# A change to a kernel

A Trainium2 kernel in raw Bass. Each change is traced through the code before it is run; then its result is given, and at the end why.

## The inputs

From the reference program:

~~~python
D_MODEL = 1024
BATCH = 1
SEQ = 512
DEPTH = 1
CHUNK = 64
N_META = 16
CONV_WIDTH = D_MODEL // 2
CONV_K = 3
SB_HEADS = 8
SB_HEAD_DIM = 64
SB_WIDTH = SB_HEADS * SB_HEAD_DIM
Q_BLOCK = 128
PEER_HEADS = 8
PEER_N_KEYS = 128
PEER_N_EXPERTS = PEER_N_KEYS * PEER_N_KEYS
PEER_TOPK = 16
PEER_KEY_DIM = 256
PEER_HALF = PEER_KEY_DIM // 2
PEER_TOKEN_BLOCK = 128
IN_WIDTH = 3 * CONV_WIDTH + 3 * SB_WIDTH + 2 * D_MODEL
EPS = 1e-6
kernel_name = "hybrid_conv_stickbreak_peer_block"
_drawn_inputs = setup_inputs
def setup_inputs(seed: int = 0) -> dict:
    key = jax.random.key(seed)
    ks = jax.random.split(key, 14)
    d = D_MODEL
    f32 = jnp.float32
    return {
        "x": jax.random.normal(ks[0], (BATCH, SEQ, d), f32),
        "meta": jax.random.normal(ks[1], (N_META, d), f32),
        "norm1_g": 1.0 + 0.05 * jax.random.normal(ks[2], (d,), f32),
        "w_in": jax.random.normal(ks[3], (d, IN_WIDTH), f32) * d ** -0.5,
        "conv_w": jax.random.normal(ks[4], (CONV_K, CONV_WIDTH), f32) * CONV_K ** -0.5,
        "w_branch_a": jax.random.normal(ks[5], (CONV_WIDTH, d), f32) * CONV_WIDTH ** -0.5,
        "w_branch_b": jax.random.normal(ks[6], (SB_WIDTH, d), f32) * SB_WIDTH ** -0.5,
        "w_out": jax.random.normal(ks[7], (d, d), f32) * d ** -0.5,
        "norm2_g": 1.0 + 0.05 * jax.random.normal(ks[8], (d,), f32),
        "peer_w_q": jax.random.normal(ks[9], (d, PEER_HEADS * PEER_KEY_DIM), f32) * d ** -0.5,
        "peer_subkeys": jax.random.normal(ks[10], (PEER_HEADS, 2, PEER_N_KEYS, PEER_HALF), f32) * PEER_HALF ** -0.5,
        "peer_u": jax.random.normal(ks[11], (PEER_N_EXPERTS, d), f32) * d ** -0.5,
        "peer_v": jax.random.normal(ks[12], (PEER_N_EXPERTS, d), f32) * 0.5,
        "final_g": 1.0 + 0.05 * jax.random.normal(ks[13], (d,), f32),
    }
def setup_inputs(seed=0):
    import zlib
    import numpy as np
    out = dict(_drawn_inputs(seed))
    spreads = {}
    factors = {}
    for name, (base, spread) in spreads.items():
        noise = np.random.default_rng([zlib.crc32(name.encode()), seed]).standard_normal(out[name].shape)
        drawn = base * np.exp(spread * noise) if base else spread * noise
        out[name] = __import__('jax').numpy.asarray(drawn.astype(out[name].dtype))
    for name, factor in factors.items():
        out[name] = (out[name] * factor).astype(out[name].dtype)
    return out
~~~

## The kernel

This version passes the check below. Parts that the changes do not touch are left out, as marked.

~~~python
from contextlib import ExitStack, contextmanager
import concourse.bass as bass
from concourse import mybir
F32 = mybir.dt.float32
U32 = mybir.dt.uint32
ALU = mybir.AluOpType
ACT = mybir.ActivationFunctionType
AX_X = mybir.AxisListType.X
P = 128
D = 1024
DC = D // P
SEQ = 512
TILES = SEQ // P
META = 16
PAD = P - META
CONV = 512
CC = CONV // P
PAIRS = 4
HEADS = 8
TOPK = 16
SEL = HEADS * TOPK
EPS = 1e-6
NEG = -3.0e38
GELU_A = 0.044715
GELU_B = 1.5957691216057308
UNIT_C, UNIT_G, UNIT_Q = 12, 16, 8
WR = 4
TURN_C, TURN_G, TURN_Q = UNIT_C // WR, UNIT_G // WR, UNIT_Q // WR
GROUP = (TILES - 1) * P
SB_HEADS = 8
BATCH = 4
NBATCH = SEL // BATCH
RING = 2 * BATCH
WOVEN = 28
EARLY = NBATCH - WOVEN
BY_DVE = {b: 2 for b in range(EARLY, EARLY + 4 + 8)}
class Chain:
    def __init__(self, eng, sem):
        self.eng, self.sem, self.base, self.k = eng, sem, 0, 0
    def link(self, ins):
        self.k += 1
        ins.then_inc(self.sem, 1)
        self.eng.wait_ge(self.sem, self.base + self.k)
    @contextmanager
    def loop(self, count, per):
        first = self.base + self.k
        with self.eng.Fori(0, count) as i:
            self.base, self.k = first + i * per, 0
            yield i
            assert self.k == per, f"{self.k} links in the loop's body"
        self.base, self.k = first + count * per, 0
def hybrid_block(nc, xT, x, g1, cw, g2, gf, sk, weights, table, out):
    with ExitStack() as ctx:
        def sb(name, shape, dt=F32):
            return ctx.enter_context(nc.sbuf_tensor(name, shape, dt))
        def sem(name):
            return ctx.enter_context(nc.semaphore(name))
# ... lines 58 to 64 left out
        g1_sb = sb("g1_sb", [P, DC])
        cw_sb = sb("cw_sb", [P, CC, 3])
# ... lines 67 to 81 left out
        sg = sb("sg", [P, 4 * P])
        mixT = sb("mixT", [P, 2, P])
        x1 = sb("x1", [P, 2, D])
# ... lines 85 to 102 left out
        idx = sb("idx", [P, 2, SEL], U32)
        gate = sb("gate", [P, 2, SEL])
        rows = sb("rows", [P, RING, 2 * D])
        stage_idx = sb("stage_idx", [P, 2, BATCH], U32)
        act = sb("act", [P, 2, BATCH])
        g_arg = sb("g_arg", [P, 2, BATCH])
        g_exp = sb("g_exp", [P, 2, BATCH])
        coef = sb("coef", [P, 2, BATCH])
        diag = sb("diag", [P, RING, P])
        pf = ctx.enter_context(nc.psum_tensor("pf", [P, 4, 512], F32))
        px = ctx.enter_context(nc.psum_tensor("px", [P, D], F32))
        py = ctx.enter_context(nc.psum_tensor("py", [P, D], F32))
        s_const = sem("s_const")
        s_masks = sem("s_masks")
        s_fill = sem("s_fill")
        w_in = [sem(f"w_in{i}") for i in range(WR)]
        x_in = sem("x_in")
        res_in = sem("res_in")
        sq_ready = sem("sq_ready")
        ssum_mm = sem("ssum_mm")
        rstd_ready = sem("rstd_ready")
        h_ready = sem("h_ready")
        c_mm = sem("c_mm")
        c_ev = sem("c_ev")
        cs_used = sem("cs_used")
        conv_done = sem("conv_done")
# ... lines 129 to 136 left out
        o_ev = sem("o_ev")
        gate_mm = sem("gate_mm")
        ge_ready = sem("ge_ready")
        br_mm = sem("br_mm")
        mix_ready = sem("mix_ready")
        x1_mm = sem("x1_mm")
        rs2_ready = sem("rs2_ready")
        h2_ready = sem("h2_ready")
# ... lines 145 to 166 left out
        def width(g):
            return P + META if g == 0 else GROUP
        def tokens(g):
            return P if g == 0 else GROUP
        def lo(g):
            return PAD if g == 0 else 0
        def col(f):
            return 0 if f == 0 else P * (f - 1)
        def h_tile(f):
            return hT[:, :, P:2 * P] if f == 0 else hT[:, :, col(f):col(f) + P]
        def first_turn(f):
            return (TURN_C + TURN_G + TURN_Q) * f if f < 2 else 2 * TURN_C + (TURN_G + TURN_Q) * f
        def gate_turn(f):
            return first_turn(f) + (TURN_C if f < 2 else 0)
        def by_dve(n):
            return BY_DVE.get(n, 0) if isinstance(n, int) else 0
        def by_dve_before(n):
            return sum(k for b, k in BY_DVE.items() if not isinstance(n, int) or b < n)
        def two_banks(u):
            b = 2 * (u % 2) if u < 6 else 0
            return pf[:, b:b + 2, :]
        acc = h2[:, 1, :]
        h2T = cs[:].rearrange("p a b n -> p (a b n)")[:, 0:D].rearrange("p (c n) -> p c n", c=DC)
        def logit_banks(f, h):
            e = h % 2
            return pf[:, 2 + e, :] if f < 2 else pf[:, 2 * e:2 * e + 2, :].rearrange("p b n -> p (b n)")
        w_unit = [wring[:, s, :].rearrange("p (c n) -> p c n", c=DC) for s in range(WR)]
        w_out_unit = wring[:, 3, :].rearrange("p (c n) -> p c n", c=2)
        def weave(chain, f, batch, before, after, links):
            peer = f > 0
            first = EARLY if f == 1 else 0
            per = links["batch"] * peer
            def step(phase, b, u, *args):
                before.get(phase, nothing)(f, *args)
                if peer:
                    batch(f - 1, first + b, u)
                after.get(phase, nothing)(f, *args)
            if f < 2:
                if f == 0:
                    before.get("head", nothing)(0)
                    after.get("head", nothing)(0)
                for b, units in enumerate(((0,), (1,), (2, 3), (4, 5))):
                    step("proj", b, b % 2, units)
                at, batches, units = 4, SB_HEADS, 6
            else:
                step("plain", 0, 0)
                at, batches, units = 1, SB_HEADS + 2, 0
            for n in range(SB_HEADS + 2):
                more = (6 + n,) if n < units else ()
                stages = [(h,) if 0 <= h < SB_HEADS else () for h in (n, n - 1, n - 2)]
                for phase, part in (("values", stages[2]), ("logits", stages[0]), ("proj", more)):
                    before.get(phase, nothing)(f, part)
                if peer and n < batches:
                    batch(f - 1, first + at + n, (at + n) % 2)
                for phase, part in (("values", stages[2]), ("sums", stages[1]), ("logits", stages[0]),
                                    ("weights", stages[1]), ("proj", more)):
                    after.get(phase, nothing)(f, part)
            at += batches
            before.get("prime", nothing)(f)
            with chain.loop(4, links["gates"] + 2 * per) as i:
                step("gates", at + 2 * i, at % 2, i)
                step("out", at + 1 + 2 * i, (at + 1) % 2, i)
            if f < 2:
                before.get("norm", nothing)(f)
                after.get("norm", nothing)(f)
            else:
                step("norm", 19, 1)
            if peer:
                with chain.loop(2, 4 * (links["topk"] + per)) as i:
                    for s in range(4):
                        step("topk", 20 + 4 * i + s, s % 2, 4 * i + s, s, i)
            else:
                for s in range(4):
                    step("topk", 0, 0, s, s, 0)
                before.get("head", nothing)(1)
                after.get("head", nothing)(1)
                before.get("start", nothing)(0)
                for s in range(4):
                    before.get("topk", nothing)(0, 4 + s, s, 1)
                    batch(0, s, s % 2)
                    after.get("topk", nothing)(0, 4 + s, s, 1)
        def tail(chain, j, batch, links):
            first = {0: NBATCH, TILES - 1: 0}.get(j, WOVEN)
            if first < NBATCH:
                with chain.loop((NBATCH - first) // 2, 2 * links["batch"]) as i:
                    for u in range(2):
                        batch(j, first + 2 * i + u, u)
        def program(chain, batch, before, after, links):
            weave(chain, 0, batch, before, after, links)
            for j in range(TILES):
                if j > 0:
                    before.get("start", nothing)(j)
                if j < TILES - 1:
                    weave(chain, j + 1, batch, before, after, links)
                tail(chain, j, batch, links)
                after.get("tile", nothing)(j)
        def nothing(*_):
            pass
        block = ctx.enter_context(nc.Block())
        @block.sync
        def _(sp_q):
            sp_q.dma_start(hT[:, :, PAD:2 * P], xT[:, :, 0:P + META]).then_inc(x_in, 16)
            sp_q.dma_start(g1_sb[:], g1).then_inc(s_const, 16)
            sp_q.dma_start(cw_sb[:], cw).then_inc(s_const, 16)
            for s in range(WR):
                sp_q.dma_start(wring[:, s, :], weights[s]).then_inc(w_in[s], 16)
            sp_q.dma_start(g2_b[:], g2.partition_broadcast(P)).then_inc(s_const, 16)
            sp_q.dma_start(gf_b[:], gf.partition_broadcast(P)).then_inc(s_const, 16)
            sp_q.dma_start(sk_sb[:], sk).then_inc(s_const, 16)
            def turn(unit, free):
                for s, (done, count) in enumerate(free):
                    sp_q.wait_ge(done, count)
                    src = weights[unit + s] if isinstance(unit, int) else \
                        weights[bass.ds(unit + s, 1)].rearrange("o p n -> (o p) n")
                    sp_q.dma_start(wring[:, s, :], src).then_inc(w_in[s], 16)
            for f in range(TILES):
                heads = [(q_mm, HEADS * f - WR + s + 1) for s in range(WR)]
                if f < 2:
                    if f > 0:
                        turn(0, heads)
                    with sp_q.Fori(1, TURN_C) as t:
                        turn(WR * t, [(c_mm, UNIT_C * f - WR + s + 1 + t * WR) for s in range(WR)])
                    turn(UNIT_C, [(c_mm, UNIT_C * f + UNIT_C - WR + s + 1) for s in range(WR)])
                else:
                    turn(UNIT_C, heads)
                with sp_q.Fori(1, TURN_G + 1) as t:
                    n = t + 4 * f
                    turn(UNIT_C + WR * t, [(gate_mm, n), (gate_mm, n), (br_mm, n), (x1_mm, n)])
                turn(UNIT_C + UNIT_G + WR, [(q_mm, HEADS * f + s + 1) for s in range(WR)])
        @block.gpsimd
        def _(pool):
            pool.wait_ge(s_fill, 1)
            nc.gpsimd.affine_select(out=ident[:], in_=ones[:], compare_op=ALU.is_equal, fill=0.0, base=0,
                                    pattern=[[-1, P]], channel_multiplier=1)
            nc.gpsimd.affine_select(out=neg_tri[:], in_=neg_ones[:], compare_op=ALU.is_ge, fill=0.0, base=0,
                                    pattern=[[-1, P]], channel_multiplier=1)
            nc.gpsimd.affine_select(out=past[:], in_=ones[:], compare_op=ALU.is_gt, fill=0.0, base=0,
                                    pattern=[[1, P]], channel_multiplier=-1)
            nc.gpsimd.iota(iota16[:], pattern=[[1, TOPK]], base=0, channel_multiplier=0,
                           allow_small_or_imprecise_dtypes=True).then_inc(s_masks, 1)
            def gather(j, b, u):
                n = NBATCH * j + b
                for s in range(BATCH):
                    slot = BATCH * u + s
                    if not (isinstance(n, int) and n < 2):
                        pool.wait_ge(v_done, BATCH * n - RING + s + 1)
                        pool.nop(nofuse=True)
                    nc.gpsimd.tensor_copy(stage_idx[:, u, s:s + 1], idx[:, j % 2, bass.ds(BATCH * b + s, 1)]).then_inc(st_idx, 1)
                    pool.wait_ge(st_idx, BATCH * n + s + 1)
                    pool.nop(nofuse=True)
                    nc.gpsimd.indirect_dma_start(
                        out=rows[:, slot, :], out_offset=None, in_=table,
                        in_offset=bass.IndirectOffsetOnAxis(ap=stage_idx[:, u, s:s + 1], axis=0),
                    ).then_inc(row_in[slot], 16)
            per_head = TOPK // BATCH
            def head_rows(j, h):
                pool.wait_ge(idx_ready, HEADS * j + h + 1)
                for b in range(per_head):
                    gather(j, per_head * h + b, b % 2)
            for j in range(TILES):
                if j == 0:
                    head_rows(0, 0)
                with pool.Fori(1 if j == 0 else 0, HEADS) as h:
                    head_rows(j, h)
        @block.scalar
        def _(eng):
            chain = Chain(eng, act_self)
            link = chain.link
            def activation(*a, **k):
                return nc.scalar.activation(*a, **k)
            def copy(o, i):
                return activation(o, i, ACT.Copy)
            def rsqrt_mean(dst, tmp, src):
                link(activation(tmp, src, ACT.Ln, scale=1.0 / D, bias=eps[:]))
                return activation(dst, tmp, ACT.Exp, scale=-0.5)
            def square(g):
                n = width(g)
                if g == 0:
                    eng.wait_ge(s_fill, 2)
                eng.wait_ge(x_in, 16 * (g + 1))
                for r in range(4):
                    if r >= 2:
                        eng.wait_ge(ssum_mm, 4 * g + r - 1)
                    dst = (h2 if r % 2 else x1)[:, 1, 0:2 * n].rearrange("p (c n) -> p c n", c=2)
                    activation(dst, hT[:, 2 * r:2 * r + 2, lo(g):lo(g) + n], ACT.Square).then_inc(sq_ready, 1)
            def head_scale(g):
                n = width(g)
                eng.wait_ge(ssum_mm, 4 * (g + 1))
                rsqrt_mean(rstd[:, 0:n], rstd[:, 0:n], pf[:, 0, 0:n]).then_inc(rstd_ready, 1)
                load_residual(g)
            def load_residual(f):
                if f >= 2:
                    eng.wait_ge(out_stored, 16 * (f - 1))
                eng.dma_start(x1[:, f % 2, :], x[P * f:P * (f + 1), :]).then_inc(res_in, 16)
            def proj(g, units):
                for u in units:
                    proj_unit(g, u)
            def proj_unit(g, u):
                n, t = width(g), tokens(g)
                bank = two_banks(u)
                new = bank[:, :, 0:n]
                eng.wait_ge(c_mm, UNIT_C * g + u + 1)
                if u < 2:
                    at = PAD if g == 0 else 2 * P
# ... lines 371 to 381 left out
                else:
# ... lines 383 to 386 left out
                    ins = copy(cs[:, u % 2, :, 0:n], new)
                ins.then_inc(c_ev, 1)
            def attn(f, heads):
                nk = f + 2
                if f >= 2 and 0 in heads:
                    load_residual(f)
                for h in heads:
                    s = sp[:, h % 2, 0:nk * P]
                    eng.wait_ge(z_mm, SB_HEADS * f + h + 1)
                    link(activation(s, logit_banks(f, h)[:, 0:nk * P], ACT.Abs))
                    link(activation(s, s, ACT.Exp, scale=-1.0))
                    activation(s, s, ACT.Ln, bias=1.0).then_inc(ln_ready, 1)
            def weights_of(f, heads):
                nk = f + 2
                for h in heads:
                    e = h % 2
                    last = sp[:, e, (nk - 1) * P:nk * P]
                    eng.wait_ge(mn_ready, SB_HEADS * f + h + 1)
                    activation(sp[:, e, 0:(nk - 1) * P], logit_banks(f, h)[:, 0:(nk - 1) * P], ACT.Exp)
                    activation(last, last, ACT.Exp).then_inc(ex_ready, 1)
            def attended(f, heads):
                for h in heads:
                    r = slice(64 * (h % 2), 64 * (h % 2) + 64)
                    eng.wait_ge(o_mm, SB_HEADS * f + h + 1)
                    copy(oT[r, h // 2, :], px[r, 0:P]).then_inc(o_ev, 1)
            def gates(f, d):
                eng.wait_ge(gate_mm, 4 * f + d + 1)
                link(activation(sg[:], pf[:, 0, :], ACT.Exp, scale=-1.0))
                link(activation(sg[:], sg[:], ACT.Ln, bias=1.0))
                activation(sg[:], sg[:], ACT.Exp, scale=-1.0).then_inc(ge_ready, 1)
            def norm(f):
                eng.wait_ge(x1_mm, 4 * (f + 1))
                copy(x1[:, f % 2, :], px[:])
                link(activation(h2[:, f % 2, :], px[:], ACT.Square, accum_out=ss2[:, 0:1]))
                rsqrt_mean(rs2[:, 0:1], ss2[:, 0:1], ss2[:, 0:1]).then_inc(rs2_ready, 1)
                if f == 0:
                    at = META + P
                    eng.dma_start(hT[:], xT[:, :, at:at + GROUP]).then_inc(x_in, 16)
            def transposed(f):
                eng.wait_ge(tr_mm, f + 1)
                eng.wait_ge(conv_done, 2 * min(f + 1, 2))
                copy(h2T, pf[:, 0:2, :].rearrange("p b (c n) -> p (b c) n", n=P)).then_inc(h2T_ready, 1)
            def query(f, h, s, i):
                eng.wait_ge(q_mm, HEADS * f + h + 1)
                copy(qh[:], pf[:, 2, 0:256]).then_inc(qh_ready, 1)
            def softmax(f, h, s, i):
                n = HEADS * f + h + 1
                eng.wait_ge(nm_ready, n)
                activation(esc[:], score[:], ACT.Exp, bias=nmax[:], accum_out=esum[:, 0:1]).then_inc(es_ready, 1)
            def batch(j, b, u):
                n = NBATCH * j + b
                eng.wait_ge(arg_ready, n + 1)
                activation(g_exp[:, u, :], g_arg[:, u, :], ACT.Exp, scale=-GELU_B).then_inc(gexp_ready, 1)
                eng.wait_ge(coef_ready, n + 1)
                if not (isinstance(n, int) and n < 2):
                    eng.wait_ge(v_done, BATCH * n - BATCH)
                for s in range(BATCH - by_dve(n)):
                    activation(diag[:, BATCH * u + s, :], ident[:], ACT.Copy,
                               scale=coef[:, u, s:s + 1]).then_inc(diag_ready, 1)
            def end_tile(j):
                eng.wait_ge(v_done, SEL * (j + 1))
                link(activation(h2[:, j % 2, :], py[:], ACT.Square, accum_out=ss2[:, 1:2]))
                rsqrt_mean(rs2[:, 1:2], ss2[:, 1:2], ss2[:, 1:2]).then_inc(rs3_ready, 1)
                eng.wait_ge(out_ready, j + 1)
                eng.dma_start(out[P * j:P * (j + 1), :], x1[:, j % 2, :]).then_inc(out_stored, 16)
            nc.scalar.preload_act_table_set("natural_log_exp_and_others")
            eng.wait_ge(s_masks, 1)
# ... lines 454 to 456 left out
                           "norm": transposed, "topk": softmax, "tile": end_tile},
# ... lines 458 to 460 left out
        def _(eng):
            chain = Chain(eng, dve_self)
            link = chain.link
            dve = nc.vector
            def head(g):
                n = width(g)
                eng.wait_ge(rstd_ready, g + 1)
                for c in range(DC):
                    h = hT[:, c, lo(g):lo(g) + n]
                    ins = dve.scalar_tensor_tensor(out=h, in0=h, scalar=g1_sb[:, c:c + 1], in1=rstd[:, 0:n],
                                                   op0=ALU.mult, op1=ALU.mult)
                ins.then_inc(h_ready, 1)
            def proj(g, units):
                for u in units:
                    if 6 <= u < 10:
                        convolve(g, u, u - 6)
                    elif u >= 10:
                        times_b(g, u, 2 * (u - 10))
            def convolve(g, u, i):
                n, t = width(g), tokens(g)
                off = n - t
                eng.wait_ge(c_ev, UNIT_C * g + u + 1)
                dve.tensor_copy(cu[:, 0:2], carry[:, i, :])
                dve.tensor_tensor(cu[:, 2:2 + n], cs[:, u % 2, 0, 0:n], cs[:, u % 2, 1, 0:n], ALU.mult).then_inc(cs_used, 1)
                eng.wait_ge(cs_used, 4 * g + i + 1)
                y = yaT[:, i, 0:t]
# ... lines 487 to 491 left out
            def times_b(g, u, i):
                n, t = width(g), tokens(g)
                eng.wait_ge(c_ev, UNIT_C * g + u + 1)
                y = yaT[:, i:i + 2, 0:t]
                dve.tensor_tensor(y, y, cs[:, u % 2, :, n - t:n], ALU.mult).then_inc(conv_done, 1)
            def attn(f, heads):
                nk = f + 2
                for h in heads:
                    s = sp[:, h % 2, 0:nk * P]
                    eng.wait_ge(ln_ready, SB_HEADS * f + h + 1)
                    link(dve.scalar_tensor_tensor(out=s, in0=logit_banks(f, h)[:, 0:nk * P], scalar=0.0, in1=s,
                                                  op0=ALU.max, op1=ALU.add))
                    dve.tensor_tensor(diagonal(f, h), diagonal(f, h), past[:], ALU.mult).then_inc(sp_ready, 1)
            def diagonal(f, h):
                return sp[:, h % 2, (f + 1) * P:(f + 2) * P]
            def sums(f, heads):
                for h in heads:
                    eng.wait_ge(tri_mm, SB_HEADS * f + h + 1)
                    dve.tensor_scalar(diagonal(f, h), logit_banks(f, h)[:, (f + 1) * P:(f + 2) * P], 0.0, None,
                                      ALU.min).then_inc(mn_ready, 1)
            def weights_of(f, heads):
                for h in heads:
                    eng.wait_ge(ex_ready, SB_HEADS * f + h + 1)
                    dve.tensor_tensor(diagonal(f, h), diagonal(f, h), past[:], ALU.mult).then_inc(at_ready, 1)
            def gates(f, d):
                n = 4 * f + d + 1
                eng.wait_ge(ge_ready, n)
                eng.wait_ge(br_mm, n)
                link(dve.tensor_tensor(sg[:], sg[:], pf[:, 1, :], ALU.mult))
                s4 = sg[:].rearrange("p (k g n) -> p k g n", k=2, g=2)
                dve.tensor_tensor(mixT[:], s4[:, :, 0, :], s4[:, :, 1, :], ALU.add).then_inc(mix_ready, 1)
            def norm(f):
                eng.wait_ge(rs2_ready, f + 1)
                if f == 0:
                    eng.wait_ge(s_const, 16 * 5)
                dve.scalar_tensor_tensor(out=h2[:, f % 2, :], in0=px[:], scalar=rs2[:, 0:1], in1=g2_b[:],
                                         op0=ALU.mult, op1=ALU.mult).then_inc(h2_ready, 1)
            def topk(f, h, s, i):
                n = HEADS * f + h + 1
                eng.wait_ge(sc_mm, n)
                eng.nop(nofuse=True)
                sc = pf[:, 3, 0:256].rearrange("p (t n) -> p t n", t=2)
                dve.max(tops[:, 0, 0:8], sc[:, 0, :])
                link(dve.max(tops[:, 1, 0:8], sc[:, 1, :]))
                eng.nop(nofuse=True)
                for t in range(2):
                    dve.max_index(topi[:, t, 0:8], tops[:, t, 0:8], sc[:, t, :])
                for t in range(2):
                    ins = dve.match_replace(rest[:, t, :], tops[:, t, 0:8], sc[:, t, :], NEG)
                ins.then_inc(sc_used, 1)
                eng.wait_ge(sc_used, n)
                eng.nop(nofuse=True)
                dve.max(tops[:, 0, 8:16], rest[:, 0, :])
                link(dve.max(tops[:, 1, 8:16], rest[:, 1, :]))
                eng.nop(nofuse=True)
                for t in range(2):
                    dve.max_index(topi[:, t, 8:16], tops[:, t, 8:16], rest[:, t, :])
                link(dve.tensor_tensor(cand[:].rearrange("p (a b) -> p a b", a=TOPK),
                                       tops[:, 0, :].unsqueeze(2).broadcast_to([P, TOPK, TOPK]),
                                       tops[:, 1, :].unsqueeze(1).broadcast_to([P, TOPK, TOPK]), ALU.add))
                dve.tensor_copy(topf[:], topi[:])
                link(dve.max(score[:, 0:8], cand[:]))
                dve.tensor_scalar(nmax[:], score[:, 0:1], -1.0, None, ALU.mult)
                dve.max_index(ci[:, 0:8], score[:, 0:8], cand[:])
                link(dve.match_replace(cand2[:], score[:, 0:8], cand[:], NEG))
                eng.nop(nofuse=True)
                dve.max(score[:, 8:16], cand2[:]).then_inc(nm_ready, 1)
                eng.wait_ge(nm_ready, n)
                eng.nop(nofuse=True)
                link(dve.max_index(ci[:, 8:16], score[:, 8:16], cand2[:]))
                dve.tensor_scalar(cab[:, 0, :], ci[:], 4, None, ALU.logical_shift_right)
                link(dve.tensor_scalar(cab[:, 1, :], ci[:], TOPK - 1, None, ALU.bitwise_and))
                link(dve.tensor_tensor(hit[:].rearrange("p t k j -> p (t k) j"),
                                       cab[:].rearrange("p t k -> p (t k)").unsqueeze(2).broadcast_to([P, 2 * TOPK, TOPK]),
                                       iota16[:].unsqueeze(1).broadcast_to([P, 2 * TOPK, TOPK]), ALU.is_equal))
                for t in range(2):
                    ins = dve.tensor_tensor(hit[:, t], hit[:, t], topf[:, t, :].unsqueeze(1).broadcast_to([P, TOPK, TOPK]), ALU.mult)
                link(ins)
                link(dve.tensor_reduce(picked[:], hit[:], AX_X, ALU.add))
                eng.wait_ge(es_ready, n)
                link(dve.reciprocal(esum[:, 1:2], esum[:, 0:1]))
                dve.tensor_scalar(gate[:, f % 2, bass.ds(TOPK * h, TOPK)], esc[:], esum[:, 1:2], None, ALU.mult)
                dve.scalar_tensor_tensor(out=idx[:, f % 2, bass.ds(TOPK * h, TOPK)], in0=picked[:, 0, :], scalar=128.0,
                                         in1=picked[:, 1, :], op0=ALU.mult, op1=ALU.add).then_inc(idx_ready, 1)
            def batch(j, b, u):
                n = NBATCH * j + b
                turn = (NBATCH // 2) * j + (b - u) // 2 if isinstance(b, int) else None
                for s in range(BATCH):
                    slot = BATCH * u + s
                    eng.wait_ge(row_in[slot], 16 * (turn + 1) if turn is not None else 8 * (n - u) + 16)
                    ins = dve.tensor_tensor_reduce(out=rows[:, slot, 0:D], in0=rows[:, slot, 0:D], in1=h2[:, j % 2, :],
                                                   scale=1.0, scalar=0.0, op0=ALU.mult, op1=ALU.add,
                                                   accum_out=act[:, u, s:s + 1])
                link(ins)
                a, arg, co = act[:, u, :], g_arg[:, u, :], coef[:, u, :]
                dve.tensor_tensor(co, a, gate[:, j % 2, bass.ds(BATCH * b, BATCH)], ALU.mult)
                link(dve.tensor_tensor(arg, a, a, ALU.mult))
                link(dve.tensor_scalar(arg, arg, GELU_A, 1.0, ALU.mult, ALU.add))
                dve.tensor_tensor(arg, arg, a, ALU.mult).then_inc(arg_ready, 1)
                eng.wait_ge(gexp_ready, n + 1)
                link(dve.tensor_scalar(a, g_exp[:, u, :], 1.0, None, ALU.add))
                link(dve.reciprocal(a, a))
                dve.tensor_tensor(co, co, a, ALU.mult).then_inc(coef_ready, 1)
                for i in range(by_dve(n)):
                    s, k = BATCH - by_dve(n) + i, by_dve_before(n) + i
                    row = rows[:, BATCH * u + s, D:2 * D]
                    if i == 0:
                        eng.wait_ge(coef_ready, n + 1)
                    if k == 0:
                        dve.tensor_scalar(acc, row, coef[:, u, s:s + 1], None, ALU.mult).then_inc(acc_done, 1)
                    else:
                        eng.wait_ge(acc_done, k)
                        dve.scalar_tensor_tensor(out=acc, in0=row, scalar=coef[:, u, s:s + 1], in1=acc,
                                                 op0=ALU.mult, op1=ALU.add).then_inc(acc_done, 1)
            def end_tile(j):
                eng.wait_ge(rs3_ready, j + 1)
                dve.scalar_tensor_tensor(out=x1[:, j % 2, :], in0=py[:], scalar=rs2[:, 1:2], in1=gf_b[:],
                                         op0=ALU.mult, op1=ALU.mult).then_inc(out_ready, 1)
            dve.memset(neg_ones[:], -1.0)
            dve.memset(ones[:], 1.0).then_inc(s_fill, 1)
            dve.memset(eps[:], EPS)
            dve.memset(hT[:, :, 0:PAD], 0.0)
            dve.memset(kT[:, :, 0:PAD], 0.0)
            dve.memset(carry[:], 0.0).then_inc(s_fill, 1)
            eng.wait_ge(s_fill, 2)
            eng.wait_ge(s_masks, 1)
            eng.wait_ge(s_const, 16 * 5)
            program(chain, batch,
                    before={"norm": norm},
                    after={"head": head, "proj": proj, "logits": attn, "sums": sums, "weights": weights_of, "gates": gates, "topk": topk, "tile": end_tile},
                    links={"batch": 5, "gates": 1, "topk": 11})
        @block.tensor
        def _(eng):
            chain = Chain(eng, None)
            mm = nc.tensor.matmul
            def weight(slot, turn):
                eng.wait_ge(w_in[slot], 16 * (turn + 1))
            def head(g):
                n = width(g)
                for r in range(4):
                    eng.wait_ge(sq_ready, 4 * g + r + 1)
                    for c in range(2):
                        ins = mm(pf[:, 0, 0:n], ones[:], (h2 if r % 2 else x1)[:, 1, c * n:(c + 1) * n],
                                 start=(r == 0 and c == 0), stop=(r == 3 and c == 1))
                    ins.then_inc(ssum_mm, 1)
            def proj(g, units):
                for u in units:
                    proj_unit(g, u)
            def proj_unit(g, u):
                n = width(g)
                slot = u % WR
                w = w_unit[slot]
                if u == 0:
                    eng.wait_ge(h_ready, g + 1)
                    if g > 0:
                        eng.wait_ge(sc_used, HEADS)
                if u >= 2:
                    eng.wait_ge(c_ev, UNIT_C * g + (u if u > 6 else u - 1))
                weight(slot, first_turn(g) + u // WR)
                if u in (2, 3):
# ... lines 652 to 660 left out
                ins.then_inc(c_mm, 1)
            def logits(f, heads):
                nk = f + 2
                for h in heads:
                    e = h % 2
                    r = slice(64 * e, 64 * e + 64)
                    if h < 2:
                        eng.wait_ge(c_ev, 6 + UNIT_C * min(f, 1))
                    for m in range(nk):
                        ins = mm(logit_banks(f, h)[:, m * P:(m + 1) * P], kT[r, h // 2, m * P:(m + 1) * P],
                                 qT[r, h // 2, col(f):col(f) + P],
                                 start=(m % 4 == 0), stop=False, skip_group_check=True)
                    ins.then_inc(z_mm, 1)
            def attn(f, heads):
                nk = f + 2
                for h in heads:
                    e = h % 2
                    eng.wait_ge(sp_ready, SB_HEADS * f + h + 1)
                    for m in range(nk):
                        mm(logit_banks(f, h)[:, m * P:(m + 1) * P], neg_tri[:], sp[:, e, m * P:(m + 1) * P],
# ... lines 681 to 685 left out
                    ins.then_inc(tri_mm, 1)
            def values(f, heads):
                nk = f + 2
                for h in heads:
                    e = h % 2
                    r = slice(64 * e, 64 * e + 64)
                    if h >= 2:
                        eng.wait_ge(o_ev, SB_HEADS * f + h - 1)
                    eng.wait_ge(at_ready, SB_HEADS * f + h + 1)
                    for m in range(nk):
                        ins = mm(px[r, 0:P], v[:, m, 64 * h:64 * h + 64], sp[:, e, m * P:(m + 1) * P],
                                 start=(m == 0), stop=(m == nk - 1))
                    ins.then_inc(o_mm, 1)
            def prime(f):
                if f == 1:
                    eng.wait_ge(acc_done, sum(BY_DVE.values()))
                    for half in range(2):
                        mm(py[:, 512 * half:512 * half + 512], ident[:], acc[:, 512 * half:512 * half + 512],
                           start=False, stop=False, skip_group_check=True)
                eng.wait_ge(res_in, 16 * (f + 1))
                eng.wait_ge(o_ev, SB_HEADS * (f + 1))
                eng.wait_ge(conv_done, 2 * min(f + 1, 2))
                for half in range(2):
                    mm(px[:, 512 * half:512 * half + 512], ident[:], x1[:, f % 2, 512 * half:512 * half + 512],
                       start=True, stop=False, skip_group_check=True)
            def gates(f, d):
                for k in range(2):
                    weight(k, gate_turn(f) + d)
                    for half in range(2):
                        for c in range(DC):
                            ins = mm(pf[:, 0, (2 * k + half) * P:(2 * k + half + 1) * P],
                                     w_unit[k][:, c, half * P:(half + 1) * P], h_tile(f)[:, c, :],
                                     start=(c == 0), stop=(c == DC - 1))
                ins.then_inc(gate_mm, 1)
                weight(2, gate_turn(f) + d)
                for k in range(2):
                    for g, src in enumerate((yaT[:, :, col(f):col(f) + P], oT)):
                        for c in range(CC):
                            ins = mm(pf[:, 1, (2 * k + g) * P:(2 * k + g + 1) * P],
                                     w_unit[2][:, CC * g + c, k * P:(k + 1) * P], src[:, c, :],
                                     start=(c == 0), stop=(c == CC - 1))
                ins.then_inc(br_mm, 1)
            def out_product(f, d):
                n = 4 * f + d + 1
                eng.wait_ge(mix_ready, n)
                weight(3, gate_turn(f) + d)
                for k in range(2):
                    for half in range(2):
                        ins = mm(px[:, 512 * half:512 * half + 512], mixT[:, k, :],
                                 w_out_unit[:, k, 512 * half:512 * half + 512],
                                 start=False, stop=False, skip_group_check=True)
                ins.then_inc(x1_mm, 1)
            def norm(f):
                eng.wait_ge(h2_ready, f + 1)
                for c in range(DC):
                    ins = nc.tensor.transpose(pf[:, c // 4, (c % 4) * P:(c % 4 + 1) * P], h2[:, f % 2, c * P:(c + 1) * P], ident[:])
                ins.then_inc(tr_mm, 1)
            def topk(f, h, s, i):
                n = HEADS * f + h + 1
                eng.wait_ge(h2T_ready, f + 1)
                weight(s, gate_turn(f) + TURN_G + i)
                for t in range(2):
                    for c in range(DC):
                        ins = mm(pf[:, 2, t * P:(t + 1) * P], w_unit[s][:, c, t * P:(t + 1) * P], h2T[:, c, :],
                                 start=(c == 0), stop=(c == DC - 1))
                ins.then_inc(q_mm, 1)
                eng.wait_ge(qh_ready, n)
                if not (f == 0 and s == 0):
                    eng.wait_ge(sc_used, n - 1)
                elif i > 0:
                    eng.wait_ge(sc_used, 4 * i)
                for t in range(2):
                    ins = mm(pf[:, 3, t * P:(t + 1) * P], qh[:, t * P:(t + 1) * P],
                             sk_sb[:, bass.ds(2 * h + t, 1), :].rearrange("p o n -> p (o n)"), start=True, stop=True)
                ins.then_inc(sc_mm, 1)
            def start_tile(j):
                eng.wait_ge(h2T_ready, j + 1)
                if j > 0:
                    eng.wait_ge(out_ready, j)
                for half in range(2):
                    mm(py[:, 512 * half:512 * half + 512], ident[:], x1[:, j % 2, 512 * half:512 * half + 512],
                       start=True, stop=False, skip_group_check=True)
            def batch(j, b, u):
                n = NBATCH * j + b
                for s in range(BATCH - by_dve(n)):
                    eng.wait_ge(diag_ready, BATCH * n - by_dve_before(n) + s + 1)
                    for half in range(2):
                        ins = mm(py[:, 512 * half:512 * half + 512], diag[:, BATCH * u + s, :],
                                 rows[:, BATCH * u + s, D + 512 * half:D + 512 * half + 512],
                                 start=False, stop=False, skip_group_check=True)
                    ins.then_inc(v_done, 1)
                for i in range(by_dve(n)):
                    eng.wait_ge(acc_done, by_dve_before(n) + i + 1)
                    mm(px[:, D - 1:D], ident[:], ones[:, 0:1], start=True, stop=True).then_inc(v_done, 1)
            eng.wait_ge(s_masks, 1)
            eng.wait_ge(s_fill, 2)
            eng.wait_ge(s_const, 16 * 5)
            program(chain, batch,
                    before={"head": head, "proj": proj, "logits": logits, "values": values, "prime": prime, "gates": gates,
                            "out": out_product, "topk": topk, "start": start_tile},
                    after={"logits": attn, "norm": norm},
                    links={"batch": 0, "gates": 0, "topk": 0})
def weight_units(np, w_in, w_branch_a, w_branch_b, w_out, w_q):
    def unit(w, *cols):
        return np.concatenate([w[:, a:b].reshape(-1, P, b - a) for a, b in cols], axis=2).transpose(1, 0, 2)
    def halves(at):
        return [unit(w_in, (at + 256 * i, at + 256 * i + 256)) for i in range(2)]
    units = halves(2048) + halves(2560) + halves(1536)
    units += [unit(w_in, (512 + P * i, 640 + P * i), (1024 + P * i, 1152 + P * i)) for i in range(4)]
    units += halves(0)
    for d in range(4):
        for k in range(2):
            at = P * (2 * d + k)
            units.append(unit(w_in, (3072 + at, 3072 + at + P), (4096 + at, 4096 + at + P)))
        cols = (256 * d, 256 * d + 256)
        units.append(np.concatenate([unit(w_branch_a, cols), unit(w_branch_b, cols)], axis=1))
        units.append(w_out[256 * d:256 * d + 256].reshape(2, P, D).transpose(1, 0, 2))
    units += [unit(w_q, (256 * h, 256 * h + 256)) for h in range(HEADS)]
    return np.ascontiguousarray(np.stack([u.reshape(P, 2048) for u in units]))
def kernel(**inputs):
    import numpy as np
    import concourse.bacc as bacc
    from concourse.bass_utils import run_bass_kernel_spmd
    a = {k: np.asarray(t) for k, t in inputs.items()}
# ... lines 810 to 823 left out
    aps = [nc.dram_tensor(k, t.shape, F32, kind="ExternalInput").ap() for k, t in arrays.items()]
    out = nc.dram_tensor("out", (SEQ, D), F32, kind="ExternalOutput").ap()
# ... lines 826 to 829 left out
~~~

## The check

Each version is built for the chip and then run in the instruction-level simulator with its race detector on. The run must end, and the outputs must be finite and agree with the reference within bounds. A version can fail by a data race, a semaphore race, a deadlock, NaN or inf, wrong values, a read of memory that it has not written, or a refusal by the build. The simulator fills memory that was never written with NaN and refuses most reads of bytes that still belong to an earlier tile. The race detector takes semaphore waits and drains, with what follows from them, as order. Queue order serves between TensorE's matmuls and transposes, except in the row-tile case below; on another engine it does not order a compute instruction's write after an earlier compute instruction's read, whatever the distance. It also counts as data races, when nothing orders them, two engines on one PSUM bank and 32-partition quadrant, reads included; two matmuls from different row tiles of one tiling mode into one bank and quadrant; and two Pool instructions in which different Q7 cores both read or both write the same 16 partitions, the cores being counted from each operand's start partition. A wait on an engine's compute instruction covers its earlier compute instructions. Most reads of SBUF or PSUM bytes last written under another tensor's name are refused, padding included.

## Change 1, to the kernel above

~~~diff
--- before.py
+++ after.py
@@ -33,7 +33,8 @@
 RING = 2 * BATCH
 WOVEN = 28
 EARLY = NBATCH - WOVEN
-BY_DVE = {b: 2 for b in range(EARLY, EARLY + 4 + 8)}
+FIRST_AT = 4
+BY_DVE = {b: 4 if b < EARLY + 4 else 3 for b in range(EARLY, EARLY + 4 + 8)}
 class Chain:
     def __init__(self, eng, sem):
         self.eng, self.sem, self.base, self.k = eng, sem, 0, 0
@@ -112,6 +113,7 @@
         pf = ctx.enter_context(nc.psum_tensor("pf", [P, 4, 512], F32))
         px = ctx.enter_context(nc.psum_tensor("px", [P, D], F32))
         py = ctx.enter_context(nc.psum_tensor("py", [P, D], F32))
+        taps_in = sem("taps_in")
         s_const = sem("s_const")
         s_masks = sem("s_masks")
         s_fill = sem("s_fill")
@@ -221,11 +223,17 @@
                 for phase, part in (("values", stages[2]), ("sums", stages[1]), ("logits", stages[0]),
                                     ("weights", stages[1]), ("proj", more)):
                     after.get(phase, nothing)(f, part)
+                if n == SB_HEADS:
+                    after.get("gate units", nothing)(f, 0)
             at += batches
             before.get("prime", nothing)(f)
-            with chain.loop(4, links["gates"] + 2 * per) as i:
-                step("gates", at + 2 * i, at % 2, i)
-                step("out", at + 1 + 2 * i, (at + 1) % 2, i)
+            step("gates", at, at % 2, 0)
+            step("out", at + 1, (at + 1) % 2, 0)
+            at += 2
+            with chain.loop(TURN_G - 1, links["gates"] + 2 * per) as i:
+                before.get("gate units", nothing)(f, 1 + i)
+                step("gates", at + 2 * i, at % 2, 1 + i)
+                step("out", at + 1 + 2 * i, (at + 1) % 2, 1 + i)
             if f < 2:
                 before.get("norm", nothing)(f)
                 after.get("norm", nothing)(f)
@@ -236,15 +244,18 @@
                     for s in range(4):
                         step("topk", 20 + 4 * i + s, s % 2, 4 * i + s, s, i)
             else:
-                for s in range(4):
-                    step("topk", 0, 0, s, s, 0)
-                before.get("head", nothing)(1)
-                after.get("head", nothing)(1)
-                before.get("start", nothing)(0)
-                for s in range(4):
-                    before.get("topk", nothing)(0, 4 + s, s, 1)
-                    batch(0, s, s % 2)
-                    after.get("topk", nothing)(0, 4 + s, s, 1)
+                for h in range(HEADS):
+                    if h == 6:
+                        before.get("head", nothing)(1)
+                    if h == HEADS - 1:
+                        after.get("head", nothing)(1)
+                    b = h - FIRST_AT
+                    if b == 0:
+                        before.get("start", nothing)(0)
+                    before.get("topk", nothing)(0, h, h % 4, h // 4)
+                    if 0 <= b < EARLY:
+                        batch(0, b, b % 2)
+                    after.get("topk", nothing)(0, h, h % 4, h // 4)
         def tail(chain, j, batch, links):
             first = {0: NBATCH, TILES - 1: 0}.get(j, WOVEN)
             if first < NBATCH:
@@ -266,8 +277,8 @@
         @block.sync
         def _(sp_q):
             sp_q.dma_start(hT[:, :, PAD:2 * P], xT[:, :, 0:P + META]).then_inc(x_in, 16)
-            sp_q.dma_start(g1_sb[:], g1).then_inc(s_const, 16)
-            sp_q.dma_start(cw_sb[:], cw).then_inc(s_const, 16)
+            sp_q.dma_start(g1_sb[:], g1).then_inc(taps_in, 16)
+            sp_q.dma_start(cw_sb[:], cw).then_inc(taps_in, 16)
             for s in range(WR):
                 sp_q.dma_start(wring[:, s, :], weights[s]).then_inc(w_in[s], 16)
             sp_q.dma_start(g2_b[:], g2.partition_broadcast(P)).then_inc(s_const, 16)
@@ -291,7 +302,7 @@
                     turn(UNIT_C, heads)
                 with sp_q.Fori(1, TURN_G + 1) as t:
                     n = t + 4 * f
-                    turn(UNIT_C + WR * t, [(gate_mm, n), (gate_mm, n), (br_mm, n), (x1_mm, n)])
+                    turn(UNIT_C + WR * t, [(gate_mm, n), (gate_mm, n), (br_mm, 2 * n), (x1_mm, n)])
                 turn(UNIT_C + UNIT_G + WR, [(q_mm, HEADS * f + s + 1) for s in range(WR)])
         @block.gpsimd
         def _(pool):
@@ -416,9 +427,9 @@
                 activation(sg[:], sg[:], ACT.Exp, scale=-1.0).then_inc(ge_ready, 1)
             def norm(f):
                 eng.wait_ge(x1_mm, 4 * (f + 1))
-                copy(x1[:, f % 2, :], px[:])
                 link(activation(h2[:, f % 2, :], px[:], ACT.Square, accum_out=ss2[:, 0:1]))
                 rsqrt_mean(rs2[:, 0:1], ss2[:, 0:1], ss2[:, 0:1]).then_inc(rs2_ready, 1)
+                copy(x1[:, f % 2, :], px[:])
                 if f == 0:
                     at = META + P
                     eng.dma_start(hT[:], xT[:, :, at:at + GROUP]).then_inc(x_in, 16)
@@ -516,14 +527,15 @@
             def gates(f, d):
                 n = 4 * f + d + 1
                 eng.wait_ge(ge_ready, n)
-                eng.wait_ge(br_mm, n)
-                link(dve.tensor_tensor(sg[:], sg[:], pf[:, 1, :], ALU.mult))
-                s4 = sg[:].rearrange("p (k g n) -> p k g n", k=2, g=2)
-                dve.tensor_tensor(mixT[:], s4[:, :, 0, :], s4[:, :, 1, :], ALU.add).then_inc(mix_ready, 1)
+                for k in range(2):
+                    eng.wait_ge(br_mm, 2 * n - 1 + k)
+                    s = sg[:, 2 * P * k:2 * P * (k + 1)]
+                    link(dve.tensor_tensor(s, s, pf[:, 1 + k, 0:2 * P], ALU.mult))
+                    dve.tensor_tensor(mixT[:, k, :], s[:, 0:P], s[:, P:2 * P], ALU.add).then_inc(mix_ready, 1)
             def norm(f):
                 eng.wait_ge(rs2_ready, f + 1)
                 if f == 0:
-                    eng.wait_ge(s_const, 16 * 5)
+                    eng.wait_ge(s_const, 16 * 3)
                 dve.scalar_tensor_tensor(out=h2[:, f % 2, :], in0=px[:], scalar=rs2[:, 0:1], in1=g2_b[:],
                                          op0=ALU.mult, op1=ALU.mult).then_inc(h2_ready, 1)
             def topk(f, h, s, i):
@@ -615,11 +627,11 @@
             dve.memset(carry[:], 0.0).then_inc(s_fill, 1)
             eng.wait_ge(s_fill, 2)
             eng.wait_ge(s_masks, 1)
-            eng.wait_ge(s_const, 16 * 5)
+            eng.wait_ge(taps_in, 16 * 2)
             program(chain, batch,
                     before={"norm": norm},
                     after={"head": head, "proj": proj, "logits": attn, "sums": sums, "weights": weights_of, "gates": gates, "topk": topk, "tile": end_tile},
-                    links={"batch": 5, "gates": 1, "topk": 11})
+                    links={"batch": 5, "gates": 2, "topk": 11})
         @block.tensor
         def _(eng):
             chain = Chain(eng, None)
@@ -708,7 +720,10 @@
                 for half in range(2):
                     mm(px[:, 512 * half:512 * half + 512], ident[:], x1[:, f % 2, 512 * half:512 * half + 512],
                        start=True, stop=False, skip_group_check=True)
-            def gates(f, d):
+            def gate_units(f, d):
+                if isinstance(d, int):
+                    if f < 2:
+                        eng.wait_ge(c_ev, UNIT_C * (f + 1))
                 for k in range(2):
                     weight(k, gate_turn(f) + d)
                     for half in range(2):
@@ -717,19 +732,20 @@
                                      w_unit[k][:, c, half * P:(half + 1) * P], h_tile(f)[:, c, :],
                                      start=(c == 0), stop=(c == DC - 1))
                 ins.then_inc(gate_mm, 1)
+            def branches(f, d):
                 weight(2, gate_turn(f) + d)
                 for k in range(2):
                     for g, src in enumerate((yaT[:, :, col(f):col(f) + P], oT)):
                         for c in range(CC):
-                            ins = mm(pf[:, 1, (2 * k + g) * P:(2 * k + g + 1) * P],
+                            ins = mm(pf[:, 1 + k, g * P:(g + 1) * P],
                                      w_unit[2][:, CC * g + c, k * P:(k + 1) * P], src[:, c, :],
                                      start=(c == 0), stop=(c == CC - 1))
-                ins.then_inc(br_mm, 1)
+                    ins.then_inc(br_mm, 1)
             def out_product(f, d):
                 n = 4 * f + d + 1
-                eng.wait_ge(mix_ready, n)
                 weight(3, gate_turn(f) + d)
                 for k in range(2):
+                    eng.wait_ge(mix_ready, 2 * n - 1 + k)
                     for half in range(2):
                         ins = mm(px[:, 512 * half:512 * half + 512], mixT[:, k, :],
                                  w_out_unit[:, k, 512 * half:512 * half + 512],
@@ -750,6 +766,8 @@
                                  start=(c == 0), stop=(c == DC - 1))
                 ins.then_inc(q_mm, 1)
                 eng.wait_ge(qh_ready, n)
+                if f == 0 and s == 0:
+                    eng.wait_ge(s_const, 16 * 3)
                 if not (f == 0 and s == 0):
                     eng.wait_ge(sc_used, n - 1)
                 elif i > 0:
@@ -779,11 +797,10 @@
                     mm(px[:, D - 1:D], ident[:], ones[:, 0:1], start=True, stop=True).then_inc(v_done, 1)
             eng.wait_ge(s_masks, 1)
             eng.wait_ge(s_fill, 2)
-            eng.wait_ge(s_const, 16 * 5)
             program(chain, batch,
-                    before={"head": head, "proj": proj, "logits": logits, "values": values, "prime": prime, "gates": gates,
-                            "out": out_product, "topk": topk, "start": start_tile},
-                    after={"logits": attn, "norm": norm},
+                    before={"head": head, "proj": proj, "logits": logits, "values": values, "prime": prime,
+                            "gate units": gate_units, "gates": branches, "out": out_product, "topk": topk, "start": start_tile},
+                    after={"logits": attn, "gate units": gate_units, "norm": norm},
                     links={"batch": 0, "gates": 0, "topk": 0})
 def weight_units(np, w_in, w_branch_a, w_branch_b, w_out, w_q):
     def unit(w, *cols):
~~~

### Trace

1. Hunks in order.
- `BY_DVE`: batches 4..7 give 4 rows to VectorE, batches 8..15 give 3; touches `acc_done`, `diag_ready`, `v_done`, `rows`, `acc`, `px[:, D-1]`.
- New semaphore `taps_in` for `g1_sb` and `cw_sb`; `s_const` now totals 48.
- `weave`: "gate units" (f, 0) follows n == 8; trip 0 of gates/out is peeled, the loop runs 3 trips; f == 0 topk is rewritten, with head(1) moved to h = 6 and 7.
- Sync: slot 2 is freed on `br_mm >= 2n`.
- Scalar `norm`: `copy(x1, px)` moves behind the `rs2_ready` instruction.
- Vector `gates`: two halves, `pf` banks 1 and 2, `mix_ready` twice, links 2.
- Vector's `s_const` wait in `norm` becomes 48 and the one ahead of its program a `taps_in` wait; Tensor's moves and becomes 48.
- Tensor `gates` splits into `gate_units` (bank 0) and `branches` (banks 1, 2); `out_product` waits per k.

2. Constants. Two DMAs increment `taps_in`, and the wait is 32, the full count. Three remain on `s_const`, and both waits are 48. `g2_b` is first read in Vector `norm(0)` behind its wait, `gf_b` later on the same engine, and `sk_sb` behind `if f == 0 and s == 0`. No partial count is waited on.

3. Batch numbering in the gate phase. For f = 1, at = 4 + 8 = 12: the peeled batches are 12 and 13, the loop covers 14..19, and topk starts at 20. For f = 2, at = 11: peeled 11, 12, loop 13..18, norm 19. Parities `at % 2` hold after `at += 2`. With first = 4, the peeled batches of f = 1 are n = 16, 17 as integers: `by_dve` is 0 and `by_dve_before` is the full sum 4·4 + 8·3 = 40, which equals the symbolic case. A Vector trip has 2 + 2·5 links, matching `links["gates"] + 2 * per`. Scalar `gates` still has two links; its table (lines 454 to 458) is left out.

4. Counts for `br_mm` and `mix_ready`. At f = 0, d = 0, n = 1: waits 1 and 2; `branches` increments once per k. At f = 3, d = 3, n = 16: waits 31 and 32, total 32. Sync at t = 1, f = 0 waits `br_mm >= 2`, the end of branches d = 0. `mix_ready` is waited at 2n−1+k in the same way. The sums agree.

5. Can early `gate_units(f, 0)` collide in bank 0? For f < 2, `c_ev >= 12(f+1)` covers the last unit's evacuation (unit 11, issued at n = 5). For f ≥ 2, even heads use banks 0 and 1; head 6 is the last. Tensor `values` of head 6 runs before n = 8's batch and waits `at_ready`, which follows `ex_ready` and `mn_ready`, so every read of those banks is ordered ahead. Weights: slots 0 and 1 of the gate turn are freed on `c_mm` or `q_mm`, already raised. The ring cannot block here.

6. Bank 2 in `branches`. Bank 2 is the logit bank of even heads (f < 2) or odd heads (f ≥ 2). `prime` waits `o_ev >= 8(f+1)`, after values of head 7, whose `at_ready` follows all logit reads. In later trips, Tensor waited `mix_ready >= 2n` in `out_product(d−1)`; that add follows both linked bank reads and `ge_ready`, so banks 0, 1 and 2 and `sg` are free. Vector reads bank 1 while Tensor writes bank 2, which are different banks. `mixT[:, k]` is rewritten after `br_mm` of d, which follows the out matmuls of d−1 in Tensor order. Scalar rewrites `sg` after `gate_mm` of d, itself behind `mix_ready`. Ordered throughout.

7. Batches with four Vector rows. At n = 4, Scalar writes no `diag`. Tensor waits `acc_done` 1..4 and raises `v_done` four times by matmuls into `px[:, D-1]`. At n = 8, s = 0, Tensor waits `diag_ready >= 32 − 16 + 1 = 17`; increments are 16 from n = 0..3 plus one. At n = 15 it waits 60 − 37 + 1 = 24, and 16 + 8 = 24. `prime(1)` waits 40. Pool's gather for n = 6 waits `v_done >= 17 + s`, raised by batch 4, which needs only its own rows. The counts hold, and no cycle forms.

8. Moved head(1). Scalar `square(1)` writes `x1[:, 1]` and `h2[:, 1]`, gated by `ssum_mm`; Tensor accumulates into bank 0 at h = 6, after `h2T_ready >= 1` freed banks 0 and 1. If square is a before hook on Scalar (that entry is in left-out lines), Scalar and Tensor meet it at h = 6 in the same order. `acc` (`h2[:, 1]`) is first written at n = 4, after Vector head waits `rstd_ready >= 2`, behind `ssum_mm >= 8`. Batches b = 0..3 still sit at h = 4..7. Nothing arises from the printed lines.

9. Moved copy in Scalar `norm`. The order is now: Square of `px` (linked), Ln (linked), Exp with `.then_inc(rs2_ready, 1)`, then `copy(x1[:, f % 2, :], px[:])`. Vector `norm` does `eng.wait_ge(rs2_ready, f + 1)` and then `scalar_tensor_tensor(... in0=px[:] ...)`. Before the change the copy preceded the incrementing instruction, so the wait covered it. Is the copy still ordered against Vector's read? At f = 0, the wait on `rs2_ready >= 1` covers instructions up to the Exp only. The one other wait is `s_const >= 48`, which concerns DMAs. The copy has no wait on `h2_ready`; the next Scalar wait, `tr_mm` in `transposed`, comes after the copy. Both instructions read all 128 partitions of both banks of `px`.

10. Do two reads count? The Trainium skill, "PSUM — Partial Sum Buffer", states that ScalarE and VectorE on one bank and quadrant collide even when both only read, and the check counts that as a data race. Both are released by the same Exp, so the pair is unordered on every schedule. This is reached if Scalar `norm` is hooked into the norm phase; its table line is left out, but Vector's wait on `rs2_ready` can be met by that function alone, so it runs.

11. Other users of the copy. `start_tile(0)` reads `x1[:, 0]` after `h2T_ready >= 1`, raised by the later Scalar copy in `transposed`, which covers it. Later Tensor writes to `px` also follow that wait. These stay ordered.

12. Weighing. Steps 2 to 8 find the counts and bank reuse of the printed lines closed, with no build or deadlock fault ahead of `norm(0)`. Steps 9 and 10 give a fault certain on every schedule at tile 0: Scalar's copy and Vector's `scalar_tensor_tensor` read `px` with no order between them. The run is expected to stop there with a PSUM bank conflict reported as a data race.

Verdict before the run: it fails with a data race (chance of passing: 4 in 100).

### Result

The version failed with a data race.

~~~text
PsumBankConflict: PSUM bank conflict (core 0): DVE READ(px) and the earlier Activation READ(px) both use PSUM bank 4, partitions 0-31, and nothing orders them: the earlier instruction is Activation instruction #83 and engine DVE is only synchronized with Activation instructions through #82.
Prior Instruction I-1954 : ACT Activation out=[dt.float32@x1_set:[[2048, 128], [1, 1024]]] in=[dt.float32@px_set:[[1024, 128], [1, 1024]], 0, 1, 0] func=ActivationFunctionType.Copy 
Current Instruction I-3424 : DVE TensorScalarPtr wait:S[s_const]>=48 out=[dt.float32@h2_set:[[2048, 128], [1, 1024]]] in=[dt.float32@px_set:[[1024, 128], [1, 1024]], dt.float32@rs2_set:[[2, 128], [1, 1]], dt.float32@g2_b_set:[[1024, 128], [1, 1024]]] op0=AluOpType.mult reverse0=False op1=AluOpType.mult reverse1=False apply_transpose=False is_tensor_scalar_addr=False is_scalar_tensor_tensor=True is_tensor_tensor_scan=False negate_second_output=False  update:S[h2_ready]++1
~~~

## Trying a fix

Steps 9 and 10 found this: ACT #83 is the moved `copy`, outside the `rs2_ready` cover that ends at #82, and unordered with DVE's `px` read in bank 4. Waiting for `h2_ready` before the copy orders both reads and keeps `rs2_ready` early.

~~~diff
--- before.py
+++ after.py
@@ -430,4 +430,5 @@
                 link(activation(h2[:, f % 2, :], px[:], ACT.Square, accum_out=ss2[:, 0:1]))
                 rsqrt_mean(rs2[:, 0:1], ss2[:, 0:1], ss2[:, 0:1]).then_inc(rs2_ready, 1)
+                eng.wait_ge(h2_ready, f + 1)
                 copy(x1[:, f % 2, :], px[:])
                 if f == 0:
~~~

Vector raises `h2_ready` with the very instruction that reads `px`, so the copy starts after that read. Vector needs only `rs2_ready` and, at tile 0, `s_const`, so no cycle forms. Later Tensor writes to `px` still follow `h2T_ready`, raised behind the copy on Scalar. Link counts stay. The remaining risk is a fault after tile 0's norm that the first run never reached, in the moved head, early gate units or larger `BY_DVE` counts. Chance of passing: 88 in 100.

The patched version passed the check.

The patched version passed, so the run confirms the ordering of the two `px` reads and the try's worry about a fault behind the first did not come true; it was not run on a chip. The wait cures the fault. It gives up the overlap of the copy with Vector's read, which share banks, and holds back what Scalar issues behind the copy, at tile 0 the load of `hT`, while the early `rs2_ready` stays. No hunk of the change was tested alone.

## Why change 1 failed

The deciding rule comes from the check and from the Trainium skill, "PSUM — Partial Sum Buffer": ScalarE and VectorE on one bank and quadrant at the same time collide even when both only read, and the check reports such a pair when nothing orders it. Before the change the copy stood ahead of the Exp, so Vector's wait covered it. A run on a chip could go wrong: that page measures an error status and wrong data for colliding readers (not run here).

The trace in hindsight. Steps 9 and 10 decided it and named the exact pair. Step 3 (Scalar links), step 8 (`square` as a before hook) and step 10 (Scalar `norm` hooked in) touched the left-out Scalar table. The message settles step 10's doubt, since the copy ran. The patched version differs from the failing one by a single wait and passes, which settles the doubts of steps 3 and 8 for the check, and bears out the counts of steps 2 to 7 with them. The trace named no second fault, and none showed.

To carry over. When an instruction that reads or writes PSUM is moved behind the one that carries the semaphore increment, list what that increment releases on other engines and check whether any of it touches the same bank and quadrant with no other order between the two; a ScalarE read against a VectorE read counts too.
